# A change to a kernel

A Trainium2 kernel in Tile. Each change is traced through the code before it is run; then its result is given, and at the end why.

## The inputs

From the reference program:

~~~python
D_MODEL = 2048
BATCH = 1
SEQ = 512
DEPTH = 1
HEAD_DIM = 128
ATTN_WIDTH = D_MODEL // 2
ATTN_HEADS = ATTN_WIDTH // HEAD_DIM
POOL_WIDTH = D_MODEL // 2
POOL_WINDOWS = (2, 4, 8, 16)
POOL_GROUPS = len(POOL_WINDOWS)
POOL_GROUP_WIDTH = POOL_WIDTH // POOL_GROUPS
DILATED_PATTERNS = ((128, 1), (512, 4), (2048, 16))
SUB_BLOCK = 128
D_FF = 4 * D_MODEL
ROPE_THETA = 10000.0
LN_EPS = 1e-5
DEEPNORM_ALPHA = (2.0 * DEPTH) ** 0.25
DEEPNORM_BETA = (8.0 * DEPTH) ** -0.25
IN_SPLITS = (ATTN_WIDTH, 2 * ATTN_WIDTH, 3 * ATTN_WIDTH, 3 * ATTN_WIDTH + POOL_WIDTH,
             3 * ATTN_WIDTH + POOL_WIDTH + D_MODEL)
IN_WIDTH = 3 * ATTN_WIDTH + POOL_WIDTH + 2 * D_MODEL
kernel_name = "dilated_attn_pool_gated_hybrid_deepnorm"
_drawn_inputs = setup_inputs
def setup_inputs(seed: int = 0) -> dict:
    key = jax.random.key(seed)
    ks = jax.random.split(key, 20)
    f32 = jnp.float32
    def nrm(k, shape, fan_in, gain=1.0):
        return jax.random.normal(k, shape, f32) * (gain * fan_in ** -0.5)
    x = jax.random.normal(ks[0], (BATCH, SEQ, D_MODEL), f32)
    positions = (jnp.arange(SEQ, dtype=jnp.int32)[None, :]
                 + jax.random.randint(ks[1], (BATCH, 1), 0, 1024, dtype=jnp.int32))
    w_in = jnp.concatenate([
        nrm(ks[2], (DEPTH, D_MODEL, 2 * ATTN_WIDTH), D_MODEL),
        nrm(ks[3], (DEPTH, D_MODEL, ATTN_WIDTH), D_MODEL, DEEPNORM_BETA),
        nrm(ks[4], (DEPTH, D_MODEL, POOL_WIDTH), D_MODEL),
        nrm(ks[5], (DEPTH, D_MODEL, 2 * D_MODEL), D_MODEL),
    ], axis=-1)
    w_pool = nrm(ks[6], (DEPTH, POOL_GROUPS, POOL_GROUP_WIDTH, POOL_GROUP_WIDTH), POOL_GROUP_WIDTH)
    pool_scale = 1.0 + 0.1 * jax.random.normal(ks[7], (DEPTH, POOL_WIDTH), f32)
    w_branch_attn = nrm(ks[8], (DEPTH, ATTN_WIDTH, D_MODEL), ATTN_WIDTH, DEEPNORM_BETA)
    w_branch_pool = nrm(ks[9], (DEPTH, POOL_WIDTH, D_MODEL), POOL_WIDTH, DEEPNORM_BETA)
    w_out = nrm(ks[10], (DEPTH, D_MODEL, D_MODEL), D_MODEL, DEEPNORM_BETA)
    ln_mix_g = 1.0 + 0.05 * jax.random.normal(ks[11], (DEPTH, D_MODEL), f32)
    ln_mix_b = 0.02 * jax.random.normal(ks[12], (DEPTH, D_MODEL), f32)
    w_ff1 = nrm(ks[13], (DEPTH, D_MODEL, D_FF), D_MODEL, DEEPNORM_BETA)
    w_ff2 = nrm(ks[14], (DEPTH, D_FF, D_MODEL), D_FF, DEEPNORM_BETA)
    ln_ff_g = 1.0 + 0.05 * jax.random.normal(ks[15], (DEPTH, D_MODEL), f32)
    ln_ff_b = 0.02 * jax.random.normal(ks[16], (DEPTH, D_MODEL), f32)
    return {"x": x, "positions": positions, "w_in": w_in, "w_pool": w_pool,
            "pool_scale": pool_scale, "w_branch_attn": w_branch_attn,
            "w_branch_pool": w_branch_pool, "w_out": w_out, "ln_mix_g": ln_mix_g,
            "ln_mix_b": ln_mix_b, "w_ff1": w_ff1, "w_ff2": w_ff2,
            "ln_ff_g": ln_ff_g, "ln_ff_b": ln_ff_b}
def setup_inputs(seed=0):
    import zlib
    import numpy as np
    out = dict(_drawn_inputs(seed))
    spreads = {}
    factors = {'pool_scale': 4.09, 'w_branch_attn': 3.165, 'ln_mix_b': 2.89, 'ln_ff_b': 2.902}
    for name, (base, spread) in spreads.items():
        noise = np.random.default_rng([zlib.crc32(name.encode()), seed]).standard_normal(out[name].shape)
        drawn = base * np.exp(spread * noise) if base else spread * noise
        out[name] = __import__('jax').numpy.asarray(drawn.astype(out[name].dtype))
    for name, factor in factors.items():
        out[name] = (out[name] * factor).astype(out[name].dtype)
    return out
~~~

## The kernel

This version passes the check below.

~~~python
from contextlib import ExitStack
import numpy as np
import concourse.bass as bass
import concourse.tile as tile
from concourse import mybir
from concourse._compat import with_exitstack
F32 = mybir.dt.float32
F32R = mybir.dt.float32r
I32 = mybir.dt.int32
AF = mybir.ActivationFunctionType
OP = mybir.AluOpType
PSUM = bass.MemoryType.PSUM
P = 128
S = 512
DM = 2048
HD = 128
NH = 8
AW = 1024
PW = 1024
DFF = 8192
WINDOWS = (2, 4, 8, 16)
PATTERNS = ((128, 1), (512, 4), (2048, 16))
THETA = 10000.0
EPS = 1e-5
ALPHA = 2.0 ** 0.25
SCALE = HD ** -0.5
NEG = -3.0e38
TWO_PI = 2.0 * np.pi
KK = 2
C_MADD, C_CNT, C_ID, C_RC, C_IF, C_W = 0, 512, 1024, 1152, 1216, 1217
def shape_constants():
    c = np.zeros((P, C_W), np.float32)
    q = np.arange(P)[:, None]
    for blk in range(4):
        dist = P * (3 - blk) + q - np.arange(P)[None, :]
        cnt = np.zeros((P, P), np.float32)
        for window, dilation in PATTERNS:
            cnt += (dist >= 0) & (dist % dilation == 0) & (dist <= window)
        c[:, C_CNT + blk * P:C_CNT + (blk + 1) * P] = cnt
        c[:, C_MADD + blk * P:C_MADD + (blk + 1) * P] = np.where(cnt > 0, 0.0, NEG)
    c[:, C_ID:C_ID + P] = np.eye(P)
    for g, w in enumerate(WINDOWS):
        c[:, C_RC + 16 * g:C_RC + 16 * g + 16] = 1.0 / np.minimum(np.arange(1, 17), w)
    half = HD // 2
    f = np.float64(THETA) ** (-np.arange(half, dtype=np.float64) / half)
    c[:, C_IF] = np.concatenate([f, f])
    return c
class Group:
    def __init__(self, w, nk, mode, act, evac, toks=(0, 4), side=()):
        self.w, self.nk, self.mode, self.act, self.evac = w, nk, mode, act, evac
        self.toks, self.side = toks, list(side)
        self.before = None
        self.ps = None
        self.keep = None
@with_exitstack
def decoder_layer(ctx: ExitStack, tc: tile.TileContext, x, positions, w_in, w_pool, pool_scale,
                  w_branch_attn, w_branch_pool, w_out, ln_mix_g, ln_mix_b, w_ff1, w_ff2,
                  ln_ff_g, ln_ff_b, consts, vectors, out):
    nc = tc.nc
    G = ctx.enter_context(tc.tile_pool(name="G", bufs=1))
    PS = ctx.enter_context(tc.tile_pool(name="PS", bufs=1, space=PSUM))
    ctx.enter_context(tc.manual_schedule())
    cst = G.tile([P, C_W], F32, name="cst")
    vec = G.tile([P, 40], F32, name="vec")
    psc, gcol, bcol = vec[:, :8], vec[:, 8:24], vec[:, 24:40]
    nh = G.tile([P, 1], F32, name="nh")
    stats = G.tile([P, 4, 4, 6], F32, name="stats")
    mv = G.tile([P, 4, 4], F32, name="mv")
    ident = cst[:, C_ID:C_ID + P]
    def split(dst_h, dst_l, src):
        nc.scalar.activation(dst_h, src, AF.Copy)
        nc.vector.tensor_tensor(dst_l, src, dst_h.bitcast(F32), op=OP.subtract)
    def act_tiles():
        return ([G.tile([P, 4, S], F32R, name="aH", bufs=4) for _ in range(4)],
                [G.tile([P, 4, S], F32R, name="aL", bufs=4) for _ in range(4)])
    groups, steps = [], []
    def add(*a, **k):
        g = Group(*a, **k)
        groups.append(g)
        return g
    raw, hi, lo = {}, {}, {}
    def load(i):
        g, k0 = steps[i]
        raw[i] = G.tile([P, KK, 512], F32, name="wr", bufs=3)
        nc.sync.dma_start(raw[i], g.w[k0 * P:(k0 + KK) * P, :].rearrange("(k p) n -> p k n", p=P))
    def split_w(i):
        g, k0 = steps[i]
        if g.keep is not None:
            if k0 % 4 == 0:
                g.keep.append((G.tile([P, 4, 512], F32R, name="kH", tag="aH", bufs=4),
                               G.tile([P, 4, 512], F32R, name="kL", tag="aL", bufs=4)))
            hi[i], lo[i] = (w[:, k0 % 4:k0 % 4 + KK] for w in g.keep[-1])
        else:
            hi[i] = G.tile([P, KK, 512], F32R, name="wh", bufs=3)
            lo[i] = G.tile([P, KK, 512], F32R, name="wl", bufs=3)
        split(hi[i], lo[i], raw.pop(i))
    def mult(i, mid):
        g, k0 = steps[i]
        t0, t1 = g.toks
        wh, wl = hi.pop(i), lo.pop(i)
        nb = 4 if g.mode == "ws" else t1 - t0
        if k0 == 0 and (g.mode == "ts" or t0 == 0):
            g.ps = [PS.tile([P, 512], F32, name="mm", bufs=6) for _ in range(nb)]
        for b in range(nb):
            if b == nb // 2:
                mid()
            for k in range(KK):
                ah, al = g.act(k0 + k)
                first, last = k0 + k == 0, k0 + k == g.nk - 1
                if g.mode == "ws":
                    c = slice(b * P, (b + 1) * P)
                    t = slice(t0 * P, t1 * P)
                    o = g.ps[b][:, t]
                    pairs = ((wh[:, k, c], ah[:, t]), (wh[:, k, c], al[:, t]), (wl[:, k, c], ah[:, t]))
                else:
                    t = slice((t0 + b) * P, (t0 + b + 1) * P)
                    o = g.ps[b]
                    pairs = ((ah[:, t], wh[:, k, :]), (ah[:, t], wl[:, k, :]), (al[:, t], wh[:, k, :]))
                for j, (l, r) in enumerate(pairs):
                    nc.tensor.matmul(o, l, r, start=first and j == 0, stop=last and j == 2)
    pos = [0, 0, 0]
    def more():
        fill(pos[1] - 2)
    def fill(i):
        while pos[1] < min(i + 3, len(steps)):
            if pos[0] == pos[1]:
                load(pos[0])
                pos[0] += 1
            split_w(pos[1])
            pos[1] += 1
            while pos[0] < min(pos[1] + 3, len(steps)):
                load(pos[0])
                pos[0] += 1
    def emit(gs):
        for g in gs:
            n = g.nk // KK
            side = list(g.side)
            if g.before is not None:
                g.before()
            for s in range(n):
                i = pos[2]
                fill(i)
                take = -(-len(side) // (n - s))
                now, side = side[:take], side[take:]
                def mid():
                    for f in now:
                        (f[0] if isinstance(f, tuple) else f)()
                mult(i, mid)
                pos[2] += 1
                if s == n - 1:
                    for b, p in enumerate(g.ps):
                        g.evac(b, p)
                for f in now:
                    if isinstance(f, tuple):
                        f[1]()
    def cols(w, n0):
        return w[:, n0:n0 + 512]
    L1s = ExitStack()
    L1 = L1s.enter_context(tc.tile_pool(name="L1", bufs=1))
    xs = []
    for c in range(4):
        xs.append(L1.tile([P, 4, 512], F32, name="xs", tag=f"mg{c}"))
    xv = x.rearrange("(t p) d -> p t d", p=P)
    xH, xL = act_tiles()
    def x_load(c, q):
        nc.sync.dma_start(xs[c][:, :, q * 256:(q + 1) * 256], xv[:, :, c * 512 + q * 256:c * 512 + (q + 1) * 256])
    def x_t(k):
        p = PS.tile([P, S], F32, name="tp", bufs=1) if k % 2 else PS.tile([P, S], F32, name="sc", bufs=1)
        for t in range(4):
            nc.tensor.transpose(p[:, t * P:(t + 1) * P], xs[k // 4][:, t, (k % 4) * P:(k % 4 + 1) * P], ident)
        split(xH[k // 4][:, k % 4, :], xL[k // 4][:, k % 4, :], p)
    def xact(k):
        return xH[k // 4][:, k % 4, :], xL[k // 4][:, k % 4, :]
    ypH = [None] * 8
    ypL = [None] * 8
    mg = [None] * 4
    qT, kT, oH, oL = [None] * NH, [None] * NH, [None] * NH, [None] * NH
    vt = {}
    uu = {}
    def u_evac(n):
        def f(b, p):
            if b % 2 == 0:
                uu[2 * n + b // 2] = TA[0].tile([P, 2, S], F32, name="uu", bufs=2)
            nc.scalar.activation(uu[2 * n + b // 2][:, b % 2, :], p, AF.Copy)
        return f
    wp = {}
    def wpool_load():
        wp["r"] = L1.tile([P, 4, 2, 256], F32, name="wpr", tag="mg0")
        wp["h"] = L1.tile([P, 4, 2, 256], F32R, name="wph", tag="mg1")
        wp["l"] = L1.tile([P, 4, 2, 256], F32R, name="wpl", tag="mg2")
        for g in range(4):
            nc.sync.dma_start(wp["r"][:, g], w_pool[g].rearrange("(k p) d -> p k d", p=P))
    def wpool_split():
        split(wp["h"], wp["l"], wp["r"])
    pooled = {}
    def pool_sum(g):
        u = uu[g]
        s, m = u, 1
        while m < WINDOWS[g]:
            d = TA[0].tile([P, 2, S], F32, name="ss", bufs=2)
            nc.vector.tensor_copy(d[:, :, :m], s[:, :, :m])
            nc.vector.tensor_add(d[:, :, m:], s[:, :, m:], s[:, :, :S - m])
            s, m = d, 2 * m
        pooled[g] = s
    def pool_diff(g):
        s, u = pooled[g], uu.pop(g)
        d = s
        rc = cst[:, C_RC + 16 * g:C_RC + 16 * g + 16]
        for b in range(2):
            nc.vector.tensor_mul(d[:, b, :16], s[:, b, :16], rc)
        nc.vector.tensor_sub(d[:, :, :16], d[:, :, :16], u[:, :, :16])
        nc.vector.scalar_tensor_tensor(d[:, :, 16:], s[:, :, 16:], 1.0 / WINDOWS[g], u[:, :, 16:],
                                       op0=OP.mult, op1=OP.subtract)
        hl = L1.tile([P, 2, 2, S], F32R, name="phl", tag="mg3")
        split(hl[:, 0], hl[:, 1], d)
        pooled[g] = (hl[:, 0], hl[:, 1])
    def pool_map(g):
        h, l = pooled.pop(g)
        for b in range(2):
            p = PS.tile([P, S], F32, name="tp" if b else "sc", bufs=1)
            for k in range(2):
                c = slice(b * P, (b + 1) * P)
                for j, (a, r) in enumerate(((wp["h"], h), (wp["h"], l), (wp["l"], h))):
                    nc.tensor.matmul(p, a[:, g, k, c], r[:, k, :], start=k == 0 and j == 0,
                                     stop=k == 1 and j == 2)
            e = 2 * g + b
            ypH[e] = L1.tile([P, S], F32R, name="ypH", tag=f"q{e}")
            ypL[e] = L1.tile([P, S], F32R, name="ypL", tag=f"k{e}")
            nc.scalar.activation(ypH[e], p, AF.Copy, scale=psc[:, e:e + 1])
            nc.vector.scalar_tensor_tensor(ypL[e], p, psc[:, e:e + 1], ypH[e].bitcast(F32),
                                           op0=OP.mult, op1=OP.subtract)
    def yp_evac(n):
        def f(b, p):
            if b == 0:
                mg[n] = L1.tile([P, 4, S], F32, name="mg", tag=f"mg{n}")
            nc.scalar.activation(mg[n][:, b, :], p, AF.Copy)
        return f
    rope = {}
    def rope_tables():
        pi = TB[0].tile([P, S], I32, name="pi")
        nc.sync.dma_start(pi, bass.AP(tensor=positions.tensor, offset=positions.offset, ap=[[0, P], [1, S]]))
        ang = TB[0].tile([P, S], F32, name="ang")
        nc.vector.tensor_copy(ang, pi)
        nc.vector.tensor_scalar(ang, ang, cst[:, C_IF:C_IF + 1], None, op0=OP.mult)
        n = TB[0].tile([P, S], F32, name="n")
        magic = 12582912.0
        nc.vector.tensor_scalar(n, ang, 1.0 / TWO_PI, magic, op0=OP.mult, op1=OP.add)
        nc.vector.tensor_scalar(n, n, magic, None, op0=OP.subtract)
        c1 = 6.28125
        c2 = float(np.float32(np.floor((TWO_PI - c1) * 2.0 ** 21) / 2.0 ** 21))
        c3 = TWO_PI - c1 - c2
        for c in (c1, c2, c3):
            nc.vector.scalar_tensor_tensor(ang, n, -c, ang, op0=OP.mult, op1=OP.add)
        nc.vector.tensor_scalar(ang, ang, 3.1415925, -3.1415925, op0=OP.min, op1=OP.max)
        sn = TB[0].tile([P, S], F32, name="sn")
        cs = TB[0].tile([P, S], F32, name="cs")
        nc.scalar.activation(n, ang, AF.Abs)
        nc.scalar.activation(sn, ang, AF.Sin)
        hp = TB[0].tile([P, 1], F32, name="hp")
        nc.vector.memset(hp, float(np.pi / 2))
        nc.scalar.activation(cs, n, AF.Sin, bias=hp, scale=-1.0)
        nc.vector.tensor_scalar(sn[64:], sn[64:], -1.0, None, op0=OP.mult)
        rope["s"], rope["c"] = sn, cs
    def qk_evac(dst, n, letter):
        def f(b, p):
            h = 4 * n + b
            dst[h] = L1.tile([P, S], F32, name=letter + "T", tag=f"{letter}{h}")
            a = TB[0].tile([P, S], F32, name="ra", bufs=2)
            r = TB[0].tile([P, S], F32, name="rb", bufs=2)
            nc.vector.tensor_mul(r[:64], p[64:], rope["s"][64:])
            nc.vector.tensor_mul(r[64:], p[:64], rope["s"][:64])
            nc.vector.tensor_mul(a, p, rope["c"])
            nc.vector.tensor_add(dst[h], a, r)
        return f
    def v_evac(n):
        def f(b, p):
            if not vt:
                vt["v"] = L1.tile([P, 4, AW], F32, name="v")
            nc.scalar.activation(vt["v"][:, b, n * 512:(n + 1) * 512], p, AF.Copy)
        return f
    sm, pT, st = {}, {}, {}
    def s1a(i):
        h, qb = divmod(i, 4)
        n = (qb + 1) * P
        p = PS.tile([P, S], F32, name="sc", bufs=1)
        nc.tensor.matmul(p[:, :n], qT[h][:, qb * P:(qb + 1) * P], kT[h][:, :n], start=True, stop=True)
        sm[i] = TC[0].tile([P, S], F32, name="sm", bufs=4)
        st[i] = TC[0].tile([P, 4], F32, name="st", bufs=4)
        o = C_MADD + (3 - qb) * P
        nc.vector.tensor_add(sm[i][:, :n], p[:, :n], cst[:, o:o + n])
        nc.vector.reduce_max(st[i][:, 0:1], sm[i][:, :n], axis=mybir.AxisListType.X)
        nc.vector.tensor_scalar(st[i][:, 1:2], st[i][:, 0:1], -SCALE, None, op0=OP.mult)
        nc.scalar.activation(sm[i][:, :n], sm[i][:, :n], AF.Exp, bias=st[i][:, 1:2], scale=SCALE)
    def s1b(i):
        h, qb = divmod(i, 4)
        n = (qb + 1) * P
        o = C_CNT + (3 - qb) * P
        nc.vector.scalar_tensor_tensor(sm[i][:, :n], sm[i][:, :n], 1.0, cst[:, o:o + n], op0=OP.mult,
                                       op1=OP.mult, accum_out=st[i][:, 2:3])
        nc.vector.reciprocal(st[i][:, 3:4], st[i][:, 2:3])
        nc.scalar.activation(sm[i][:, :n], sm[i][:, :n], AF.Copy, scale=st[i][:, 3:4])
    def s2(i):
        h, qb = divmod(i, 4)
        if qb == 0:
            pT[h] = TC[0].tile([P, 4, S], F32, name="pT")
        p = PS.tile([P, S], F32, name="tp", bufs=1)
        for k in range(qb + 1):
            nc.tensor.transpose(p[:, k * P:(k + 1) * P], sm[i][:, k * P:(k + 1) * P], ident)
        nc.vector.tensor_copy(pT[h][:, :qb + 1, qb * P:(qb + 1) * P],
                              p[:, :(qb + 1) * P].rearrange("p (k q) -> p k q", q=P))
        sm.pop(i)
    def s3(h):
        p = PS.tile([P, S], F32, name="tp", bufs=1)
        for k in range(4):
            nc.tensor.matmul(p[:, k * P:], vt["v"][:, k, h * HD:(h + 1) * HD], pT[h][:, k, k * P:],
                             start=k == 0, stop=k == 3)
        oH[h] = L1.tile([P, S], F32R, name="oH", tag=f"q{h}")
        oL[h] = L1.tile([P, S], F32R, name="oL", tag=f"k{h}")
        split(oH[h], oL[h], p)
    def attention(s):
        def mid():
            if 0 <= s - 1 < 32:
                s1b(s - 1)
            if 0 <= s - 3 < 32:
                s2(s - 3)
            if s < 32:
                s1a(s)
        def end():
            if 0 <= s - 3 < 32 and (s - 3) % 4 == 3:
                s3((s - 3) // 4)
        return mid, end
    def gp_evac(n):
        def f(b, p):
            g = TC[0].tile([P, S], F32, name="sg", bufs=2)
            nc.scalar.activation(g, p, AF.Sigmoid)
            nc.vector.tensor_mul(mg[n][:, b, :], mg[n][:, b, :], g)
        return f
    sA = {}
    def ga_evac(n):
        def f(b, p):
            if b == 0:
                sA[n] = TC[0].tile([P, 4, S], F32, name="sA", tag="pT", bufs=1)
            nc.scalar.activation(sA[n][:, b, :], p, AF.Sigmoid)
        return f
    mH, mL = [None] * 4, [None] * 4
    def ba_evac(n):
        def f(b, p):
            nc.vector.tensor_mul(sA[n][:, b, :], sA[n][:, b, :], p)
            nc.vector.tensor_add(mg[n][:, b, :], mg[n][:, b, :], sA[n][:, b, :])
        return f
    def m_split(n):
        def f():
            mH[n] = G.tile([P, 4, S], F32R, name="aH", bufs=4)
            mL[n] = G.tile([P, 4, S], F32R, name="aL", bufs=4)
            for b in range(4):
                split(mH[n][:, b, :], mL[n][:, b, :], mg[n][:, b, :])
        return f
    L2 = {}
    yv = x.rearrange("(t p) d -> p t d", p=P)
    def o_evac(n, t0):
        def f(b, p):
            t = t0 + b
            a = L2["acc"][:, t, n * 512:(n + 1) * 512]
            nc.vector.scalar_tensor_tensor(a, a, ALPHA, p, op0=OP.mult, op1=OP.add)
            nc.vector.bn_stats(stats[:, t, n, :], a)
        return f
    def ln_stat(t):
        nc.vector.bn_aggr(mv[:, t, 0:2], stats[:, t])
        nc.vector.tensor_scalar(mv[:, t, 2:3], mv[:, t, 1:2], EPS, None, op0=OP.add)
        nc.gpsimd.tensor_tensor(mv[:, t, 3:4], mv[:, t, 2:3], nh, op=OP.pow)
    yH, yL = mH, mL
    def ln1_norm(t0):
        for t in (t0, t0 + 1):
            ln_stat(t)
        for t in (t0, t0 + 1):
            nc.vector.tensor_scalar(L2["acc"][:, t], L2["acc"][:, t], mv[:, t, 0:1], mv[:, t, 3:4],
                                    op0=OP.subtract, op1=OP.mult)
    def ln1_t(t0, j):
        p = PS.tile([P, 2, 2 * P], F32, name="sc" if j % 2 else "tp", bufs=1)
        y = L2["p"].tile([P, 2, 2 * P], F32, name="rl", bufs=2)
        for e in range(2):
            k = 2 * j + e
            for t in range(2):
                nc.tensor.transpose(p[:, e, t * P:(t + 1) * P], L2["acc"][:, t0 + t, k * P:(k + 1) * P], ident)
        for e in range(2):
            k = 2 * j + e
            nc.scalar.activation(y[:, e], p[:, e], AF.Identity, bias=bcol[:, k:k + 1], scale=gcol[:, k:k + 1])
        c = slice(2 * j % 4, 2 * j % 4 + 2)
        t = slice(t0 * P, (t0 + 2) * P)
        split(yH[j // 2][:, c, t], yL[j // 2][:, c, t], y)
    def ln1_side(t0):
        return [lambda: ln1_norm(t0)] + [lambda j=j: ln1_t(t0, j) for j in range(8)]
    def ln1_finish(t, op, v):
        a = L2["acc"][:, t]
        nc.vector.tensor_tensor(a, a, L2[v], op=op)
    def yact(k):
        return yH[k // 4][:, k % 4, :], yL[k // 4][:, k % 4, :]
    hH, hL = {}, {}
    def ff1_evac(n):
        def f(b, p):
            if b == 0:
                hH[n] = L2["p"].tile([P, 4, S], F32R, name="hH", bufs=4)
                hL[n] = L2["p"].tile([P, 4, S], F32R, name="hL", bufs=4)
            r = L2["p"].tile([P, S], F32, name="rl", bufs=2)
            nc.scalar.activation(r, p, AF.Relu)
            nc.scalar.activation(hH[n][:, b, :], r, AF.Square)
            nc.vector.tensor_mul(r, r, r)
            nc.vector.tensor_tensor(hL[n][:, b, :], r, hH[n][:, b, :].bitcast(F32), op=OP.subtract)
        return f
    def hact(c):
        return lambda k: (hH[2 * c + k // 4][:, k % 4, :], hL[2 * c + k // 4][:, k % 4, :])
    def ff2_evac(c, n, t0):
        def f(b, p):
            t = t0 + b
            a = L2["acc"][:, t, n * 512:(n + 1) * 512]
            if c == 0:
                nc.vector.scalar_tensor_tensor(a, a, ALPHA, p, op0=OP.mult, op1=OP.add)
            else:
                nc.vector.tensor_add(a, a, p)
            if c == 7:
                nc.vector.bn_stats(stats[:, t, n, :], a)
        return f
    ov = out.rearrange("(t p) d -> p t d", p=P)
    def ln_out(t):
        ln_stat(t)
        for n in range(2):
            c = slice(n * 1024, (n + 1) * 1024)
            a = L2["acc"][:, t, c]
            nc.vector.scalar_tensor_tensor(a, a, mv[:, t, 0:1], L2["g"][:, c], op0=OP.subtract, op1=OP.mult)
            nc.vector.scalar_tensor_tensor(a, a, mv[:, t, 3:4], L2["b"][:, c], op0=OP.mult, op1=OP.add)
            nc.sync.dma_start(ov[:, t, c], a)
    OFF = {"q": 0, "k": AW, "v": 2 * AW, "u": 3 * AW, "ga": 3 * AW + PW, "gp": 3 * AW + PW + DM}
    def win(name, n):
        return cols(w_in, OFF[name] + n * 512)
    U = [add(win("u", n), 16, "ws", xact, u_evac(n)) for n in range(2)]
    V = [add(win("v", n), 16, "ts", xact, v_evac(n)) for n in range(2)]
    Bp = [add(cols(w_branch_pool, n * 512), 8, "ws", lambda k: (ypH[k], ypL[k]), yp_evac(n)) for n in range(4)]
    Q = [add(win("q", n), 16, "ws", xact, qk_evac(qT, n, "q")) for n in range(2)]
    K = [add(win("k", n), 16, "ws", xact, qk_evac(kT, n, "k")) for n in range(2)]
    GP = [add(win("gp", n), 16, "ws", xact, gp_evac(n)) for n in range(4)]
    GB = []
    for n in range(4):
        GB.append(add(win("ga", n), 16, "ws", xact, ga_evac(n)))
        GB.append(add(cols(w_branch_attn, n * 512), 8, "ws", lambda k: (oH[k], oL[k]), ba_evac(n)))
    mact = lambda k: (mH[k // 4][:, k % 4, :], mL[k // 4][:, k % 4, :])
    O = [add(cols(w_out, n * 512), 16, "ts", mact, o_evac(n, 0)) for n in range(3)]
    O += [add(cols(w_out, 1536), 16, "ts", mact, o_evac(3, t0), toks=(t0, t0 + 2)) for t0 in (0, 2)]
    F = [add(cols(w_ff1, 0), 16, "ws", yact, lambda b, p: None, toks=(0, 2)),
         add(cols(w_ff1, 0), 16, "ws", yact, ff1_evac(0), toks=(2, 4))]
    FF = list(F)
    def ff1(n):
        FF.append(add(cols(w_ff1, n * 512), 16, "ws", yact, ff1_evac(n)))
    def ff2(c):
        w = w_ff2[c * 1024:(c + 1) * 1024, :]
        for n in range(4):
            FF.append(add(cols(w, n * 512), 8, "ts", hact(c), ff2_evac(c, n, 0)))
    for n in (1, 2, 3):
        ff1(n)
    for c in range(7):
        ff2(c)
        if c < 6:
            ff1(2 * c + 4)
            ff1(2 * c + 5)
    ff2(7)
    for g in groups:
        for k in range(0, g.nk, KK):
            steps.append((g, k))
    TA, TB, TC = [None], [None], [None]
    nc.scalar.dma_start(cst[:, C_ID:C_ID + P], consts[:, C_ID:C_ID + P])
    for c, q, w in ((0, 0, 0), (0, 1, 1), (1, 0, 2), (1, 1, None), (2, 0, None), (2, 1, None), (3, 0, None), (3, 1, None)):
        x_load(c, q)
        if w is not None:
            load(w)
    pos[0] = 3
    nc.scalar.dma_start(vec, vectors)
    nc.scalar.dma_start(cst[:, C_ID + P:], consts[:, C_ID + P:])
    nc.scalar.dma_start(cst[:, :C_ID], consts[:, :C_ID])
    nc.vector.memset(nh, -0.5)
    warm = L1.tile([P, 512], mybir.dt.bfloat16, name="warm", tag="q0")
    nc.vector.memset(warm, 0.0)
    p = PS.tile([P, 512], F32, name="mm", bufs=6)
    for i in range(8):
        nc.tensor.matmul(p, warm[:, :P], warm, start=True, stop=True)
    x_t(0)
    x_t(1)
    U[0].side = [lambda k=k: x_t(k) for k in range(2, 16)] + [wpool_load]
    with tc.tile_pool(name="TA", bufs=1) as TA[0]:
        U[1].side = [wpool_split]
        for g in range(4):
            (U[1], V[0])[g // 2].side += [lambda g=g: pool_sum(g), lambda g=g: pool_diff(g), lambda g=g: pool_map(g)]
        emit(U)
        emit(V)
        emit(Bp[:1])
    with tc.tile_pool(name="TB", bufs=1) as TB[0]:
        Bp[2].side = [rope_tables]
        emit(Bp[1:])
        emit(Q + K)
    with tc.tile_pool(name="TC", bufs=1) as TC[0]:
        at = [attention(s) for s in range(36)]
        for n in range(4):
            GP[n].side = at[8 * n:8 * n + 8]
        GB[0].side = at[32:]
        emit(GP)
        for n in range(4):
            if n == 3:
                GB[7].side = [m_split(0), m_split(1), m_split(2)]
            emit(GB[2 * n:2 * n + 2])
        m_split(3)()
    L1s.close()
    L2s = ctx.enter_context(ExitStack())
    L2["p"] = L2s.enter_context(tc.tile_pool(name="L2", bufs=1))
    L2["acc"] = L2["p"].tile([P, 4, DM], F32, name="acc")
    for t in range(4):
        nc.scalar.dma_start(L2["acc"][:, t], yv[:, t])
    L2["g"] = L2["p"].tile([P, DM], F32, name="hH", bufs=4)
    L2["b"] = L2["p"].tile([P, DM], F32, name="hL", bufs=4)
    def bcast(v):
        return bass.AP(tensor=v.tensor, offset=v.offset, ap=[[0, P], [1, DM]])
    nc.scalar.dma_start(L2["g"], bcast(ln_mix_g))
    nc.scalar.dma_start(L2["b"], bcast(ln_mix_b))
    l0, l2 = ln1_side(0), ln1_side(2)
    nop = lambda: None
    O[4].side = [l0[0], nop] + l0[1:7]
    F[0].side = [(l2[0], l0[7]), l0[8]] + l2[1:7]
    F[1].side = [l2[7], l2[8]] + [nop] * 6
    FF[2].side = [lambda t=t: ln1_finish(t, OP.mult, "g") for t in range(4)]
    FF[2].side += [lambda t=t: ln1_finish(t, OP.add, "b") for t in range(4)]
    emit(O)
    emit(F[:1])
    F[1].ps = F[0].ps
    emit(F[1:])
    def gb():
        L2["g"] = L2["p"].tile([P, DM], F32, name="g2", tag="hH", bufs=4)
        L2["b"] = L2["p"].tile([P, DM], F32, name="b2", tag="hL", bufs=4)
        nc.scalar.dma_start(L2["g"], bcast(ln_ff_g))
        nc.scalar.dma_start(L2["b"], bcast(ln_ff_b))
    FF[-4].side = [gb]
    for g in FF[-2:]:
        g.keep = []
    FF[-3].side = [(lambda: None, more)] * 4
    emit(FF[2:-2])
    for t in range(4):
        ts = slice(t * P, (t + 1) * P)
        for n in (2, 3):
            g = FF[n - 4]
            p = PS.tile([P, 512], F32, name="mm", bufs=6)
            for k in range(8):
                if t == 0 and k % KK == 0:
                    more()
                ah, al = g.act(k)
                wh, wl = (w[:, k % 4] for w in g.keep[k // 4])
                for j, (l, r) in enumerate(((ah, wh), (ah, wl), (al, wh))):
                    nc.tensor.matmul(p, l[:, ts], r, start=k + j == 0, stop=k == 7 and j == 2)
            ff2_evac(7, n, t)(0, p)
        ln_out(t)
_INS = ["x", "positions", "w_in", "w_pool", "pool_scale", "w_branch_attn", "w_branch_pool", "w_out",
        "ln_mix_g", "ln_mix_b", "w_ff1", "w_ff2", "ln_ff_g", "ln_ff_b"]
def kernel(**inputs):
    import concourse.bacc as bacc
    from concourse.bass_utils import run_bass_kernel_spmd
    nc = bacc.Bacc("TRN2", target_bir_lowering=False, num_devices=1)
    arrays, args = {}, []
    def give(name, a):
        a = np.ascontiguousarray(a)
        arrays[f"in_{name}"] = a
        args.append(nc.dram_tensor(f"in_{name}", a.shape, mybir.dt.from_np(a.dtype), kind="ExternalInput").ap())
    for name in _INS:
        give(name, np.asarray(inputs[name])[0])
    give("consts", shape_constants())
    give("vectors", np.concatenate([np.asarray(inputs[n])[0].reshape(-1, P).T
                                    for n in ("pool_scale", "ln_mix_g", "ln_mix_b")], axis=1))
    args.append(nc.dram_tensor("out_0", (S, DM), F32, kind="ExternalOutput").ap())
    with tile.TileContext(nc) as tc:
        decoder_layer(tc, *args)
    r = run_bass_kernel_spmd(nc, [arrays], core_ids=[0])
    return r.results[0]["out_0"].reshape(1, S, DM)
~~~

## The check

Each version is built for the chip and then run in the instruction-level simulator with its race detector on. The run must end, and the outputs must be finite and agree with the reference within bounds. A version can fail by a data race, a semaphore race, a deadlock, NaN or inf, wrong values, a read of memory that it has not written, or a refusal by the build. The simulator fills memory that was never written with NaN and refuses most reads of bytes that still belong to an earlier tile. Tile gives a tile its slot at its first write; tiles of one tag take their slots in the order in which the code first writes them, while other ready work may be reordered; a deadlock over slots is found when the kernel is built. The race detector takes semaphore waits and drains, with what follows from them, as order. Queue order serves between TensorE's matmuls and transposes, except in the row-tile case below; on another engine it does not order a compute instruction's write after an earlier compute instruction's read, whatever the distance. It also counts as data races, when nothing orders them, two engines on one PSUM bank and 32-partition quadrant, reads included; two matmuls from different row tiles of one tiling mode into one bank and quadrant; and two Pool instructions in which different Q7 cores both read or both write the same 16 partitions, the cores being counted from each operand's start partition. A wait on an engine's compute instruction covers its earlier compute instructions. Most reads of SBUF or PSUM bytes last written under another tensor's name are refused, padding included.

## Change 1, to the kernel above

~~~diff
--- before.py
+++ after.py
@@ -51,14 +51,15 @@
         self.toks, self.side = toks, list(side)
         self.before = None
         self.ps = None
-        self.keep = None
+        self.order = (0, 1, 2, 3)
 @with_exitstack
 def decoder_layer(ctx: ExitStack, tc: tile.TileContext, x, positions, w_in, w_pool, pool_scale,
                   w_branch_attn, w_branch_pool, w_out, ln_mix_g, ln_mix_b, w_ff1, w_ff2,
-                  ln_ff_g, ln_ff_b, consts, vectors, out):
+                  ln_ff_g, ln_ff_b, consts, vectors, out, h_parts, h_rest, y_parts):
     nc = tc.nc
     G = ctx.enter_context(tc.tile_pool(name="G", bufs=1))
-    PS = ctx.enter_context(tc.tile_pool(name="PS", bufs=1, space=PSUM))
+    PSs = ctx.enter_context(ExitStack())
+    PS = PSs.enter_context(tc.tile_pool(name="PS", bufs=1, space=PSUM))
     ctx.enter_context(tc.manual_schedule())
     cst = G.tile([P, C_W], F32, name="cst")
     vec = G.tile([P, 40], F32, name="vec")
@@ -80,19 +81,16 @@
         return g
     raw, hi, lo = {}, {}, {}
     def load(i):
+        if not isinstance(steps[i], tuple):
+            return steps[i].load()
         g, k0 = steps[i]
         raw[i] = G.tile([P, KK, 512], F32, name="wr", bufs=3)
         nc.sync.dma_start(raw[i], g.w[k0 * P:(k0 + KK) * P, :].rearrange("(k p) n -> p k n", p=P))
     def split_w(i):
-        g, k0 = steps[i]
-        if g.keep is not None:
-            if k0 % 4 == 0:
-                g.keep.append((G.tile([P, 4, 512], F32R, name="kH", tag="aH", bufs=4),
-                               G.tile([P, 4, 512], F32R, name="kL", tag="aL", bufs=4)))
-            hi[i], lo[i] = (w[:, k0 % 4:k0 % 4 + KK] for w in g.keep[-1])
-        else:
-            hi[i] = G.tile([P, KK, 512], F32R, name="wh", bufs=3)
-            lo[i] = G.tile([P, KK, 512], F32R, name="wl", bufs=3)
+        if not isinstance(steps[i], tuple):
+            return steps[i].split()
+        hi[i] = G.tile([P, KK, 512], F32R, name="wh", bufs=3)
+        lo[i] = G.tile([P, KK, 512], F32R, name="wl", bufs=3)
         split(hi[i], lo[i], raw.pop(i))
     def mult(i, mid):
         g, k0 = steps[i]
@@ -119,6 +117,7 @@
                 for j, (l, r) in enumerate(pairs):
                     nc.tensor.matmul(o, l, r, start=first and j == 0, stop=last and j == 2)
     pos = [0, 0, 0]
+    late = []
     def more():
         fill(pos[1] - 2)
     def fill(i):
@@ -143,13 +142,15 @@
                 take = -(-len(side) // (n - s))
                 now, side = side[:take], side[take:]
                 def mid():
+                    if late:
+                        late.pop(0)()
                     for f in now:
                         (f[0] if isinstance(f, tuple) else f)()
                 mult(i, mid)
                 pos[2] += 1
                 if s == n - 1:
-                    for b, p in enumerate(g.ps):
-                        g.evac(b, p)
+                    for b in g.order[:len(g.ps)]:
+                        g.evac(b, g.ps[b])
                 for f in now:
                     if isinstance(f, tuple):
                         f[1]()
@@ -356,11 +357,12 @@
                 split(mH[n][:, b, :], mL[n][:, b, :], mg[n][:, b, :])
         return f
     L2 = {}
+    acc = []
     yv = x.rearrange("(t p) d -> p t d", p=P)
     def o_evac(n, t0):
         def f(b, p):
             t = t0 + b
-            a = L2["acc"][:, t, n * 512:(n + 1) * 512]
+            a = acc[t][:, n * 512:(n + 1) * 512]
             nc.vector.scalar_tensor_tensor(a, a, ALPHA, p, op0=OP.mult, op1=OP.add)
             nc.vector.bn_stats(stats[:, t, n, :], a)
         return f
@@ -373,7 +375,7 @@
         for t in (t0, t0 + 1):
             ln_stat(t)
         for t in (t0, t0 + 1):
-            nc.vector.tensor_scalar(L2["acc"][:, t], L2["acc"][:, t], mv[:, t, 0:1], mv[:, t, 3:4],
+            nc.vector.tensor_scalar(acc[t], acc[t], mv[:, t, 0:1], mv[:, t, 3:4],
                                     op0=OP.subtract, op1=OP.mult)
     def ln1_t(t0, j):
         p = PS.tile([P, 2, 2 * P], F32, name="sc" if j % 2 else "tp", bufs=1)
@@ -381,7 +383,7 @@
         for e in range(2):
             k = 2 * j + e
             for t in range(2):
-                nc.tensor.transpose(p[:, e, t * P:(t + 1) * P], L2["acc"][:, t0 + t, k * P:(k + 1) * P], ident)
+                nc.tensor.transpose(p[:, e, t * P:(t + 1) * P], acc[t0 + t][:, k * P:(k + 1) * P], ident)
         for e in range(2):
             k = 2 * j + e
             nc.scalar.activation(y[:, e], p[:, e], AF.Identity, bias=bcol[:, k:k + 1], scale=gcol[:, k:k + 1])
@@ -391,43 +393,163 @@
     def ln1_side(t0):
         return [lambda: ln1_norm(t0)] + [lambda j=j: ln1_t(t0, j) for j in range(8)]
     def ln1_finish(t, op, v):
-        a = L2["acc"][:, t]
-        nc.vector.tensor_tensor(a, a, L2[v], op=op)
+        nc.vector.tensor_tensor(acc[t], acc[t], L2[v], op=op)
+    def y_save(t):
+        if t < 2:
+            for n in (1, 3):
+                c = slice(n * 512, (n + 1) * 512)
+                nc.vector.tensor_tensor(acc[t + 2][:, c], acc[t + 2][:, c], acc[t][:, c], op=OP.subtract)
+        nc.gpsimd.dma_start(y_parts[t], acc[t])
     def yact(k):
         return yH[k // 4][:, k % 4, :], yL[k // 4][:, k % 4, :]
-    hH, hL = {}, {}
-    def ff1_evac(n):
-        def f(b, p):
-            if b == 0:
-                hH[n] = L2["p"].tile([P, 4, S], F32R, name="hH", bufs=4)
-                hL[n] = L2["p"].tile([P, 4, S], F32R, name="hL", bufs=4)
+    def ff1_evac(g):
+        R = {}
+        def parts(j):
+            tags = ("h4", "h5", "h6") if j == 0 or g == 15 else ("h1", "h2", "h3")
+            r = R.pop(j)
+            for d, a, b, op in ((4, 0, 2, OP.add), (5, 4, 1, OP.subtract), (6, 1, 0, OP.subtract), (7, 3, 5, OP.subtract)):
+                nc.vector.tensor_tensor(r[:, d], r[:, a], r[:, b], op=op)
+            h = L2["p"].tile([P, 8, 256], F32R, name="hpH", tag=tags[1])
+            l = L2["p"].tile([P, 8, 256], F32R, name="hpL", tag=tags[2])
+            s = 0 if g >= 14 else 1
+            split(h[:, s:], l[:, s:], r[:, s:])
+            q = 2 * (g % 2) + j
+            for e, v in enumerate((h, l)):
+                nc.gpsimd.dma_start(h_parts[g // 2, e, :, :, q].rearrange("s p f -> p s f"), v[:, 1:].bitcast(F32))
+                if g >= 14:
+                    nc.gpsimd.dma_start(h_rest[e, :, q], v[:, 0].bitcast(F32))
+        def f(b, p):
+            j = b % 2
+            if b < 2:
+                R[j] = L2["p"].tile([P, 8, 256], F32, name="hpR", tag="h4" if j == 0 or g == 15 else "h1")
             r = L2["p"].tile([P, S], F32, name="rl", bufs=2)
             nc.scalar.activation(r, p, AF.Relu)
-            nc.scalar.activation(hH[n][:, b, :], r, AF.Square)
-            nc.vector.tensor_mul(r, r, r)
-            nc.vector.tensor_tensor(hL[n][:, b, :], r, hH[n][:, b, :].bitcast(F32), op=OP.subtract)
-        return f
-    def hact(c):
-        return lambda k: (hH[2 * c + k // 4][:, k % 4, :], hL[2 * c + k // 4][:, k % 4, :])
-    def ff2_evac(c, n, t0):
-        def f(b, p):
-            t = t0 + b
-            a = L2["acc"][:, t, n * 512:(n + 1) * 512]
-            if c == 0:
-                nc.vector.scalar_tensor_tensor(a, a, ALPHA, p, op0=OP.mult, op1=OP.add)
+            nc.scalar.activation(R[j][:, 2 * (b // 2):2 * (b // 2) + 2], r, AF.Square)
+            if b >= 2:
+                if g == 15:
+                    parts(j)
+                else:
+                    late.append(lambda: parts(j))
+        return f
+    MO = (("11", 1), ("21", 3), ("22", 7), ("11", 4), ("E", 6), ("22", 5), ("21", 2))
+    first_tags = {"11": "w0", "21": "w1", "22": "w2", "12": "w3", "E": "w4"}
+    hop, part, PS2 = {}, {}, [None]
+    seeded = {1: (2, 0), 2: (2, 512), 6: (0, 0), 3: (0, 512)}
+    def h_load(c, m):
+        v = L2["p"].tile([P, 2, 4, 256], F32R, name="hop", tag=f"h{m}")
+        for e in range(2):
+            nc.gpsimd.dma_start(v[:, e], h_parts[c, e, MO[m][1] - 1])
+        hop[m] = v
+    def w_rows(c, k):
+        return w_ff2[c * 1024:(c + 1) * 1024].rearrange("(a k b p) n -> k p a b n", a=2, k=2, b=2)[k]
+    class Unit:
+        def __init__(self, c, u):
+            self.c, self.u, self.b, self.tag, self.next = c, u, {}, {}, None
+        def get(self, role):
+            self.b[role] = L2["p"].tile([P, 4, 512], F32, name="w2", tag=self.tag[role])
+            if role != "E":
+                k, n = int(role[0]) - 1, int(role[1]) - 1
+                c0 = self.u * 1024 + n * 512
+                for a in range(2):
+                    nc.sync.dma_start(self.b[role][:, 2 * a:2 * a + 2], w_rows(self.c, k)[:, a, :, c0:c0 + 512])
+        def give(self, role, new):
+            if self.next is None:
+                spare.append(self.tag[role])
             else:
-                nc.vector.tensor_add(a, a, p)
-            if c == 7:
-                nc.vector.bn_stats(stats[:, t, n, :], a)
-        return f
+                self.next.tag[new] = self.tag[role]
+                if new != "E":
+                    self.next.get(new)
+    class Piece:
+        def __init__(self, unit, j):
+            self.u, self.j = unit, j
+        def load(self):
+            pass
+        def split(self):
+            u, j = self.u, self.j
+            b = u.b
+            m, half = divmod(j, 2)
+            self.h = G.tile([P, KK, 512], F32R, name="wh", bufs=3)
+            self.l = G.tile([P, KK, 512], F32R, name="wl", bufs=3)
+            split(self.h, self.l, b[MO[m][0]][:, 2 * half:2 * half + 2])
+            tt = nc.vector.tensor_tensor
+            if j == 3:
+                tt(b["11"], b["12"], b["11"], op=OP.subtract)
+            elif j == 5:
+                u.get("E")
+                tt(b["E"], b["22"], b["12"], op=OP.subtract)
+                u.give("12", "11")
+            elif j == 7:
+                tt(b["22"], b["22"], b["11"], op=OP.subtract)
+                u.give("11", "21")
+            elif j == 9:
+                tt(b["21"], b["21"], b["22"], op=OP.subtract)
+                u.give("E", "22")
+            elif j == 11:
+                u.give("22", "12")
+            elif j == 13:
+                u.give("21", "E")
+        def mult(self):
+            u, (m, half) = self.u, divmod(self.j, 2)
+            if half == 0:
+                u.ps = PS2[0].tile([P, 2, 512], F32, name="pp", bufs=4)
+            a = hop[m]
+            for t in range(2):
+                for k in range(KK):
+                    q = 2 * half + k
+                    s = slice(t * P, (t + 1) * P)
+                    ah, al = a[:, 0, q, s], a[:, 1, q, s]
+                    for j, (l, r) in enumerate(((ah, self.h[:, k]), (ah, self.l[:, k]), (al, self.h[:, k]))):
+                        nc.tensor.matmul(u.ps[:, t], l, r, start=q + j == 0, stop=q == 3 and j == 2)
+            if half:
+                p = part[u.u, m]
+                if u.c == 0 and m not in seeded:
+                    nc.scalar.activation(p, u.ps, AF.Copy)
+                else:
+                    nc.vector.tensor_tensor(p, p, u.ps, op=OP.add)
+                if u.u == 1:
+                    h_load(u.c + 1, m)
+                elif u.c == 7 and m in (2, 3, 4):
+                    tail_load(m)
+    spare, kept, rest = [], [], {}
+    def bcast(v):
+        return bass.AP(tensor=v.tensor, offset=v.offset, ap=[[0, P], [1, DM]])
+    def tail_load(m):
+        if m == 2:
+            rest["h"] = L2["p"].tile([P, 2, 4, 256], F32R, name="hop", tag="h2")
+            for e in range(2):
+                nc.gpsimd.dma_start(rest["h"][:, e], h_rest[e])
+        else:
+            rest[m] = L2["p"].tile([P, DM], F32, name="ln", tag=f"h{m}")
+            nc.gpsimd.dma_start(rest[m], bcast(ln_ff_g if m == 3 else ln_ff_b))
+    class Last:
+        def __init__(self, j):
+            self.j = j
+        def load(self):
+            n, k, a = self.j // 4, self.j // 2 % 2, self.j % 2
+            self.r = G.tile([P, KK, 512], F32, name="wr", bufs=3)
+            nc.sync.dma_start(self.r, w_rows(7, k)[:, a, :, (2 + n) * 512:(3 + n) * 512])
+        def split(self):
+            if self.j < 3:
+                h = G.tile([P, KK, 512], F32R, name="wh", bufs=3)
+                l = G.tile([P, KK, 512], F32R, name="wl", bufs=3)
+            else:
+                v = L2["p"].tile([P, 2, KK, 512], F32R, name="wk", tag=spare.pop(0))
+                h, l = v[:, 0], v[:, 1]
+            split(h, l, self.r)
+            kept.append((h, l))
+    def combine(u):
+        def f(m, a, b):
+            return lambda: nc.vector.tensor_tensor(part[u, m], part[u, a], part[u, b], op=OP.add)
+        return [f(5, 0, 5), f(4, 5, 4), f(2, 2, 5), f(2, 2, 3), f(6, 6, 4), f(3, 3, 4), f(1, 1, 0)]
+    def block(t, n):
+        return part[n // 2, (6, 3, 1, 2)[2 * (t // 2) + n % 2]][:, t % 2]
     ov = out.rearrange("(t p) d -> p t d", p=P)
     def ln_out(t):
         ln_stat(t)
-        for n in range(2):
-            c = slice(n * 1024, (n + 1) * 1024)
-            a = L2["acc"][:, t, c]
-            nc.vector.scalar_tensor_tensor(a, a, mv[:, t, 0:1], L2["g"][:, c], op0=OP.subtract, op1=OP.mult)
-            nc.vector.scalar_tensor_tensor(a, a, mv[:, t, 3:4], L2["b"][:, c], op0=OP.mult, op1=OP.add)
+        for n in range(4):
+            a, c = block(t, n), slice(n * 512, (n + 1) * 512)
+            nc.vector.scalar_tensor_tensor(a, a, mv[:, t, 0:1], rest[3][:, c], op0=OP.subtract, op1=OP.mult)
+            nc.vector.scalar_tensor_tensor(a, a, mv[:, t, 3:4], rest[4][:, c], op0=OP.mult, op1=OP.add)
             nc.sync.dma_start(ov[:, t, c], a)
     OFF = {"q": 0, "k": AW, "v": 2 * AW, "u": 3 * AW, "ga": 3 * AW + PW, "gp": 3 * AW + PW + DM}
     def win(name, n):
@@ -447,24 +569,18 @@
     O += [add(cols(w_out, 1536), 16, "ts", mact, o_evac(3, t0), toks=(t0, t0 + 2)) for t0 in (0, 2)]
     F = [add(cols(w_ff1, 0), 16, "ws", yact, lambda b, p: None, toks=(0, 2)),
          add(cols(w_ff1, 0), 16, "ws", yact, ff1_evac(0), toks=(2, 4))]
-    FF = list(F)
-    def ff1(n):
-        FF.append(add(cols(w_ff1, n * 512), 16, "ws", yact, ff1_evac(n)))
-    def ff2(c):
-        w = w_ff2[c * 1024:(c + 1) * 1024, :]
-        for n in range(4):
-            FF.append(add(cols(w, n * 512), 8, "ts", hact(c), ff2_evac(c, n, 0)))
-    for n in (1, 2, 3):
-        ff1(n)
-    for c in range(7):
-        ff2(c)
-        if c < 6:
-            ff1(2 * c + 4)
-            ff1(2 * c + 5)
-    ff2(7)
+    F += [add(cols(w_ff1, n * 512), 16, "ws", yact, ff1_evac(n)) for n in range(1, 16)]
+    for g in F:
+        g.order = (0, 2, 1, 3)
+    units = [Unit(c, u) for c in range(8) for u in range(2)][:-1]
+    for a, b in zip(units, units[1:]):
+        a.next = b
+    units[0].tag = dict(first_tags)
+    pieces = [Piece(u, j) for u in units for j in range(14)]
     for g in groups:
         for k in range(0, g.nk, KK):
             steps.append((g, k))
+    steps += pieces + [Last(j) for j in range(8)]
     TA, TB, TC = [None], [None], [None]
     nc.scalar.dma_start(cst[:, C_ID:C_ID + P], consts[:, C_ID:C_ID + P])
     for c, q, w in ((0, 0, 0), (0, 1, 1), (1, 0, 2), (1, 1, None), (2, 0, None), (2, 1, None), (3, 0, None), (3, 1, None)):
@@ -509,49 +625,73 @@
     L1s.close()
     L2s = ctx.enter_context(ExitStack())
     L2["p"] = L2s.enter_context(tc.tile_pool(name="L2", bufs=1))
-    L2["acc"] = L2["p"].tile([P, 4, DM], F32, name="acc")
     for t in range(4):
-        nc.scalar.dma_start(L2["acc"][:, t], yv[:, t])
-    L2["g"] = L2["p"].tile([P, DM], F32, name="hH", bufs=4)
-    L2["b"] = L2["p"].tile([P, DM], F32, name="hL", bufs=4)
-    def bcast(v):
-        return bass.AP(tensor=v.tensor, offset=v.offset, ap=[[0, P], [1, DM]])
-    nc.scalar.dma_start(L2["g"], bcast(ln_mix_g))
-    nc.scalar.dma_start(L2["b"], bcast(ln_mix_b))
+        acc.append(L2["p"].tile([P, DM], F32, name="acc", tag=f"w{t}"))
+        nc.scalar.dma_start(acc[t], yv[:, t])
+    L2["g"] = L2["p"].tile([P, DM], F32, name="ln", tag="h0")
+    L2["b"] = L2["p"].tile([P, DM], F32, name="ln", tag="w4")
+    for v, w in (("g", ln_mix_g), ("b", ln_mix_b)):
+        nc.scalar.dma_start(L2[v], bcast(w))
     l0, l2 = ln1_side(0), ln1_side(2)
     nop = lambda: None
     O[4].side = [l0[0], nop] + l0[1:7]
     F[0].side = [(l2[0], l0[7]), l0[8]] + l2[1:7]
     F[1].side = [l2[7], l2[8]] + [nop] * 6
-    FF[2].side = [lambda t=t: ln1_finish(t, OP.mult, "g") for t in range(4)]
-    FF[2].side += [lambda t=t: ln1_finish(t, OP.add, "b") for t in range(4)]
+    F[2].side = [lambda v=v: nc.scalar.activation(L2[v], L2[v], AF.Copy, scale=ALPHA) for v in "gb"]
+    for t in range(4):
+        F[2].side.append(lambda t=t: ln1_finish(t, OP.mult, "g"))
+        F[3].side.append(lambda t=t: ln1_finish(t, OP.add, "b"))
+    F[4].side = [lambda t=t: y_save(t) for t in range(4)]
+    F[14].side = [lambda r=r: units[0].get(r) for r in ("11", "21", "22", "12")] + [lambda: h_load(0, 0)]
+    F[15].side = [nop] * 4 + [lambda m=m: h_load(0, m) for m in (1, 2, 3)]
     emit(O)
     emit(F[:1])
     F[1].ps = F[0].ps
     emit(F[1:])
-    def gb():
-        L2["g"] = L2["p"].tile([P, DM], F32, name="g2", tag="hH", bufs=4)
-        L2["b"] = L2["p"].tile([P, DM], F32, name="b2", tag="hL", bufs=4)
-        nc.scalar.dma_start(L2["g"], bcast(ln_ff_g))
-        nc.scalar.dma_start(L2["b"], bcast(ln_ff_b))
-    FF[-4].side = [gb]
-    for g in FF[-2:]:
-        g.keep = []
-    FF[-3].side = [(lambda: None, more)] * 4
-    emit(FF[2:-2])
+    PSs.close()
+    PS2[0] = ctx.enter_context(tc.tile_pool(name="PS2", bufs=1, space=PSUM))
+    for m in (4, 5, 6):
+        h_load(0, m)
+    tiles = [G.tile([P, 4, 512], F32, name="part", tag="aH" if i < 4 else "aL", bufs=4) for i in range(7)]
+    for u in range(2):
+        for m in range(7):
+            i = 7 * u + m
+            part[u, m] = tiles[i // 2][:, 2 * (i % 2):2 * (i % 2) + 2]
+            if m in seeded:
+                t, c = seeded[m]
+                nc.sync.dma_start(part[u, m], y_parts[t:t + 2, :, u * 1024 + c:u * 1024 + c + 512].rearrange("t p c -> p t c"))
+    for p in pieces:
+        fill(pos[2])
+        if late:
+            late.pop(0)()
+        p.mult()
+        pos[2] += 1
+        if p.j == 13 and (p.u.c, p.u.u) == (6, 1):
+            late.extend(combine(1))
+    late.extend(combine(0))
+    for n in range(2):
+        for t in range(4):
+            late.append(lambda t=t, n=n: nc.vector.bn_stats(stats[:, t, n, :], block(t, n)))
     for t in range(4):
-        ts = slice(t * P, (t + 1) * P)
-        for n in (2, 3):
-            g = FF[n - 4]
-            p = PS.tile([P, 512], F32, name="mm", bufs=6)
-            for k in range(8):
-                if t == 0 and k % KK == 0:
-                    more()
-                ah, al = g.act(k)
-                wh, wl = (w[:, k % 4] for w in g.keep[k // 4])
-                for j, (l, r) in enumerate(((ah, wh), (ah, wl), (al, wh))):
-                    nc.tensor.matmul(p, l[:, ts], r, start=k + j == 0, stop=k == 7 and j == 2)
-            ff2_evac(7, n, t)(0, p)
+        ps = PS2[0].tile([P, 2, 512], F32, name="pp", bufs=4)
+        s = slice(t % 2 * P, (t % 2 + 1) * P)
+        for j in range(8):
+            if t == 0:
+                more()
+                for f in late[:2]:
+                    f()
+                del late[:2]
+            n, k, a = j // 4, j // 2 % 2, j % 2
+            op = (rest["h"], hop[6], hop[0], hop[1])[2 * (t // 2) + k]
+            h, l = kept[j]
+            for e in range(KK):
+                ah, al = op[:, 0, 2 * a + e, s], op[:, 1, 2 * a + e, s]
+                for i, (x0, w0) in enumerate(((ah, h[:, e]), (ah, l[:, e]), (al, h[:, e]))):
+                    nc.tensor.matmul(ps[:, n], x0, w0, start=j % 4 + e + i == 0, stop=j % 4 == 3 and e == 1 and i == 2)
+            if j % 4 == 3:
+                v = block(t, 2 + n)
+                nc.vector.tensor_tensor(v, v, ps[:, n], op=OP.add)
+                nc.vector.bn_stats(stats[:, t, 2 + n, :], v)
         ln_out(t)
 _INS = ["x", "positions", "w_in", "w_pool", "pool_scale", "w_branch_attn", "w_branch_pool", "w_out",
         "ln_mix_g", "ln_mix_b", "w_ff1", "w_ff2", "ln_ff_g", "ln_ff_b"]
@@ -570,6 +710,9 @@
     give("vectors", np.concatenate([np.asarray(inputs[n])[0].reshape(-1, P).T
                                     for n in ("pool_scale", "ln_mix_g", "ln_mix_b")], axis=1))
     args.append(nc.dram_tensor("out_0", (S, DM), F32, kind="ExternalOutput").ap())
+    args.append(nc.dram_tensor("h_parts", (8, 2, 7, P, 4, 256), F32, kind="Internal").ap())
+    args.append(nc.dram_tensor("h_rest", (2, P, 4, 256), F32, kind="Internal").ap())
+    args.append(nc.dram_tensor("y_parts", (4, P, DM), F32, kind="Internal").ap())
     with tile.TileContext(nc) as tc:
         decoder_layer(tc, *args)
     r = run_bass_kernel_spmd(nc, [arrays], core_ids=[0])
~~~

### Trace

1. The hunks in order.
   - `Group` gets `order` in place of `keep`, three DRAM scratch arguments are added, and `PS` sits in its own `ExitStack`.
   - `load` and `split_w` dispatch to objects in `steps`. `mid` pops one entry of `late` per step, and evacuation follows `g.order`.
   - `acc` becomes four tiles, tags `w0`..`w3`. `y_save` writes `y_parts` from the Pool queue.
   - `ff1_evac` builds eight operand combinations under tags `h1`..`h6` and stores them in `h_parts` and `h_rest`.
   - `Unit`, `Piece`, `Last`, `combine` and `block` replace the second feed-forward product, with seven products per `Unit`, tags `w0`..`w4`, `h0`..`h6`, and PSUM tag `pp`.
   - `ln_out` reads `block` and `rest`. `F` holds all the first-layer groups.
   - The emission tail, `part` tiles and Internal DRAM tensors are new.

2. Is the algebra right? R rows 0 and 1 hold hidden half 0 for tokens 0-255 and 256-511; rows 2 and 3 hold hidden half 1. With token halves swapped, row4 = S1, row5 = S2, row6 = S3, row7 = S4. On the weight side j=3 makes "11" = B12-B11 (T1), j=5 makes E = B22-B12 (T3), j=7 makes "22" = B22-T1 (T2), and j=9 makes "21" = B21-T2 (-T4). The products are P1, P2, P3, P5, P7, P6, -P4 for m = 0..6. `combine` gives m=1: P1+P2; m=2: P3+P1+P6+P5; m=6: P1+P6+P7-P4; m=3: P5+P1+P6+P7. `(6,3,1,2)` in `block` matches with the swapped halves. The arithmetic closes.

3. Are the residual seeds right? Product m=3 enters both block 3 and block 2, so seed (0,512) would reach tokens 256-511 too. `y_save` subtracts `acc[t]` from `acc[t + 2]` for n = 1 and 3 beforehand, which cancels it. `scale=ALPHA` on g and b runs in `F[2]`, before the four multiplications. Closed.

4. Does hidden index order agree between operand and weights? `q = 2 * (g % 2) + j` with `b // 2` as the half, against `"(a k b p) n -> k p a b n"`: a is g%2, k is b//2, b is b%2. They agree.

5. Space. L2 before: acc 32 KiB, hH 32, hL 32, rl 4, which is 100 KiB. After: twelve tags of 8 KiB (w0..w4, h0..h6) plus rl 4, again 100 KiB. G is unchanged in its large tags. PSUM: `pp` is 4 KiB, two banks, times 4, so eight banks, and `PSs.close()` comes first. A single matmul writes `u.ps[:, t]`, one bank. No growth.

6. Legality of the new DMAs. `h_load` moves float32 DRAM into a float32r tile, which is a cast; the Trainium skill's DMA page gives casts to GpSimd's queue only, and the code uses `nc.gpsimd.dma_start`. The weight loads on sync are float32 to float32. Legal.

7. Which group is `F[i]`? `F` starts with two entries, both for weight group 0 (`toks=(0, 2)` and `toks=(2, 4)`). Then `for n in range(1, 16)` appends fifteen. So F[2] is g=1, F[14] is g=13, F[15] is g=14, F[16] is g=15. The list has 17 entries.

8. Tag order in a middle trip, g=5 (F[6]). End of F[6]: order 0,2,1,3 makes R[0] under `h4`, then R[1] under `h1`, and puts parts(0), parts(1) in `late`. At F[7] step 0 parts(0) writes h5, h6; at step 1 parts(1) writes h2, h3. Every reader is a vector or scalar instruction or a store issued before the next group's R. Nothing waits forward.

9. Same walk at F[14] (g=13). Its five sides run at steps 0..4: weight tiles into w0..w3, where `acc` was last read by `y_save` in F[4], and hop[0] into `h0`, last used as L2["g"] in F[2]. No later first-layer group uses h0 or w0..w3. This closes.

10. Same walk at F[15] (g=14). Sides: `[nop] * 4 + [lambda m=m: h_load(0, m) for m in (1, 2, 3)]`, seven items over eight steps, so hop[1], hop[2], hop[3] are written at steps 4, 5, 6 under h1, h2, h3. The late parts of g=13 ran at steps 0 and 1, so the slots are free to them. Then comes F[15]'s own evacuation with g=14. For b=1, j=1: `tag="h4" if j == 0 or g == 15 else "h1"`; g is not 15, so R[1] takes `h1`, after hop[1].

11. Can hop[1] be released before that write? Its readers are `Piece.mult` with m=1 in units (0,0) and (0,1), which read `hop[m]` and whose matmuls are emitted only after all of F. The next tile, hop[1] of chunk 1, is loaded after unit (0,1). So tag h1's single slot stays with hop[1] until unit (0,1) has multiplied.

12. Who waits? The first write of R[1] for g=14 is the scalar `Square` in F[15]'s evacuation. It waits for TensorE to finish unit (0,1). In `manual_schedule` the scalar queue keeps code order, and ScalarE is strict FIFO by the Trainium skill's PSUM page. Behind that Square stand the Relu evacuations of g=15 and the `split` copies that give `wh` for most of F[16] and for every Piece. TensorE cannot reach unit (0,1) without them. The cycle is Square, PE unit (0,1), scalar splits, Square.

13. Could any other order free it? With bufs=1, tiles of a tag are first written in code order, so R[1] cannot go ahead of hop[1]. parts(1) of g=14 meets the same with h2 and h3 against hop[2], hop[3]. The special case `g == 15` keeps h1..h3 free only in F[16], while the loads sit one group earlier.

14. Remaining places. `late` is empty before `PSs.close()`, since g=15 calls `parts(j)` at once. The tail operands rest["h"], hop[6], hop[0], hop[1] are rows 0, 2, 1, 3, as needed. The DRAM write-then-read order of `h_parts` depends on Tile's tracking, whose lines are not printed.

15. Weighing: the arithmetic, space and operands hold. The slot cycle over h1 (then h2, h3) is certain on every schedule and would be found while building, before any value exists. The forecast is a deadlock.

Verdict before the run: it deadlocks (chance of passing: 4 in 100).

### Result

The version deadlocked.

~~~text
DeadlockException: Deadlock detected!
Tile wr_11873 (needed by I-11874, InstDMACopy from kernel.py::88) is waiting for a slot of tag 'wr' (without tag= or offset=, a tile's tag is its name) of pool 'G' (bufs=3); all of that tag's slots are held by wr_11763, wr_11796, wr_11829.
Tile hpR_11862 (needed by I-11865, InstActivation from kernel.py::427) is waiting for a slot of tag 'h1' of pool 'L2' (bufs=1); all of that tag's slots are held by hop_11744.
If the tiles on a line above must be live at the same time, raise bufs= for their tag or give some of them another tag.
  line 716, in kernel: with tile.TileContext(nc) as tc:
~~~

## Trying a fix

Steps 10 to 12 found this fault. `hop_11744`, the holder of tag `h1`, is the `hop[1]` loaded in `F[15]`; `hpR_11862`, at line 427, is the waiting R[1] of g=14. The `wr_11873` line is likely a follower. The loads belong in `F[16]`, where g=15 avoids `h1` to `h3`.

~~~diff
--- before.py
+++ after.py
@@ -644,5 +644,5 @@
     F[4].side = [lambda t=t: y_save(t) for t in range(4)]
     F[14].side = [lambda r=r: units[0].get(r) for r in ("11", "21", "22", "12")] + [lambda: h_load(0, 0)]
-    F[15].side = [nop] * 4 + [lambda m=m: h_load(0, m) for m in (1, 2, 3)]
+    F[16].side = [nop] * 4 + [lambda m=m: h_load(0, m) for m in (1, 2, 3)]
     emit(O)
     emit(F[:1])
~~~

In F[16] the late parts of g=14 run at steps 0 and 1, and the three loads follow at steps 4 to 6, so h1 to h3 have only earlier users to wait for; g=15 takes h4 to h6. No tile or byte is added. The remaining risk is a fault hidden so far, in the DRAM round trip, the partial sums or the tail; the operands, tags and counts there were walked and hold. Chance of passing: 80 in 100.

The patched version passed the check.

The patched version passes the simulator check, which confirms that `F[15]` was the wrong group for the three loads; it was not run on a chip. The patch cures the fault for the check and keeps the change's design. It gives up one group of lead for hop[1] to hop[3]. Another place, which no run tested, is `ff1_evac`: `g >= 14` in place of all three tests `g == 15`.

## Why change 1 failed

The rule comes from the check: a single-slot tag passes to its next tile only after the last use of the tile written before it, and first writes keep code order. A load placed ahead must therefore follow every other tile of its tag that has to be written before the loaded tile's own last use can be reached. Before the change `hH` and `hL` had four slots each, and no second-layer operand was loaded early into a tag that a first-layer evacuation still needed.

On a chip. The build stops while the instructions are being ordered, so no program exists and nothing reaches a chip.

The trace in hindsight. Steps 7 and 10 to 12 decided it: the offset between `F[i]` and g, the tag `h1` for g=14, and hop[1] living into unit (0,1).

Step 11 is false in "is loaded after unit (0,1)": `if u.u == 1:` with `h_load(u.c + 1, m)` loads it inside that unit, straight after its m=1 product. Step 12 likewise says "waits for TensorE to finish unit (0,1)", where only that m=1 product is needed. The cycle stands all the same.

Recounting the 100 KiB of L2, the eight PSUM banks and the side steps gives the trace's values.

Step 14 left the `h_parts` ordering to unprinted lines; the patched version keeps those DMAs and passes, which settles it for the check. No second fault showed.

To carry over. When loads into reused single-slot tags are hung on a list of groups, work out which group each list index really is, and check that, between the load and the last use of the loaded tile, no group on which that last use depends writes another tile of the same tag.
